# A change to a kernel

A Trainium2 kernel in Tile for eight cores. Each change is traced through the code before it is run; then its result is given, and at the end why.

## The inputs

From the reference program:

~~~python
D_MODEL = 1024
BATCH = 1
SEQ = 256
DEPTH = 2
HEAD_DIM = 64
MLA_HEADS = 6
MLA_NOPE = 64
MLA_ROPE = 32
MLA_V = 64
MLA_Q_RANK = 256
MLA_KV_RANK = 128
ROPE_THETA = 10000.0
MLA_Q_BLOCK = 128
MOBA_HEADS = 6
MOBA_BLOCK = 256
MOBA_TOPK = 3
MOBA_Q_CHUNK = 32
DIL_PATTERNS = ((128, 1), (512, 4), (2048, 16))
DIL_GROUP_HEADS = 4
DIL_HEADS = DIL_GROUP_HEADS * len(DIL_PATTERNS)
N_ALIBI = DIL_HEADS + MOBA_HEADS
N_BRANCHES = 3
D_FF = 2816
NORM_EPS = 1e-6
NEG_INF = -1e30
MLA_IN = MLA_Q_RANK + MLA_KV_RANK + MLA_ROPE
MOBA_IN = 3 * MOBA_HEADS * HEAD_DIM
DIL_IN = 3 * DIL_HEADS * HEAD_DIM
GATE_IN = N_BRANCHES * D_MODEL
IN_COLS = MLA_IN + MOBA_IN + DIL_IN + GATE_IN
MLA_OUT = MLA_HEADS * MLA_V
MOBA_OUT = MOBA_HEADS * HEAD_DIM
DIL_OUT = DIL_GROUP_HEADS * HEAD_DIM
kernel_name = 'hybrid_mla_moba_dilated_block'
_drawn_inputs = setup_float32
def setup_float32(seed: int = 0) -> dict:
    key = jax.random.key(0)
    ks = jax.random.split(key, 20)
    def nrm(k, shape, fan_in):
        return jax.random.normal(k, shape, jnp.float32) * (fan_in ** -0.5)
    def gain(k, shape):
        return 1.0 + 0.01 * jax.random.normal(k, shape, jnp.float32)
    return {
        'x': jax.random.normal(ks[0], (BATCH, SEQ, D_MODEL), jnp.float32),
        'ffn1_norm': gain(ks[1], (DEPTH, D_MODEL)),
        'ffn1_w_gate': nrm(ks[2], (DEPTH, D_MODEL, D_FF), D_MODEL),
        'ffn1_w_up': nrm(ks[3], (DEPTH, D_MODEL, D_FF), D_MODEL),
        'ffn1_w_down': nrm(ks[4], (DEPTH, D_FF, D_MODEL), D_FF),
        'mix_norm': gain(ks[5], (DEPTH, D_MODEL)),
        'w_in': nrm(ks[6], (DEPTH, D_MODEL, IN_COLS), D_MODEL),
        'q_norm': gain(ks[7], (DEPTH, MLA_Q_RANK)),
        'w_uq': nrm(ks[8], (DEPTH, MLA_Q_RANK, MLA_HEADS * (MLA_NOPE + MLA_ROPE)), MLA_Q_RANK),
        'kv_norm': gain(ks[9], (DEPTH, MLA_KV_RANK)),
        'w_ukv': nrm(ks[10], (DEPTH, MLA_KV_RANK, MLA_HEADS * (MLA_NOPE + MLA_V)), MLA_KV_RANK),
        'w_br_mla': nrm(ks[11], (DEPTH, MLA_OUT, D_MODEL), MLA_OUT),
        'w_br_moba': nrm(ks[12], (DEPTH, MOBA_OUT, D_MODEL), MOBA_OUT),
        'w_br_dil': nrm(ks[13], (DEPTH, DIL_OUT, D_MODEL), DIL_OUT),
        'w_out': nrm(ks[14], (DEPTH, D_MODEL, D_MODEL), D_MODEL),
        'ffn2_norm': gain(ks[15], (DEPTH, D_MODEL)),
        'ffn2_w_gate': nrm(ks[16], (DEPTH, D_MODEL, D_FF), D_MODEL),
        'ffn2_w_up': nrm(ks[17], (DEPTH, D_MODEL, D_FF), D_MODEL),
        'ffn2_w_down': nrm(ks[18], (DEPTH, D_FF, D_MODEL), D_FF),
        'final_norm': gain(ks[19], (D_MODEL,)),
    }
def setup_float32(seed=0):
    import zlib
    import numpy as np
    out = dict(_drawn_inputs(seed))
    spreads = {}
    factors = {'ffn1_norm': 8.0,
     'mix_norm': 8.0,
     'q_norm': 8.0,
     'kv_norm': 8.0,
     'ffn2_norm': 8.0,
     'final_norm': 5.682}
    for name, (base, spread) in spreads.items():
        noise = np.random.default_rng([zlib.crc32(name.encode()), seed]).standard_normal(out[name].shape)
        drawn = base * np.exp(spread * noise) if base else spread * noise
        out[name] = jnp.asarray(drawn.astype(out[name].dtype))
    for name, factor in factors.items():
        out[name] = (out[name] * factor).astype(out[name].dtype)
    return out
def setup_inputs():
    return {k: jnp.asarray(v).astype(jnp.bfloat16) for k, v in setup_float32(0).items()}
~~~

## The kernel

This version passes the check below. Parts that the changes do not touch are left out, as marked.

~~~python
import numpy as np
import ml_dtypes
import concourse.bass as bass
from concourse import mybir
F32 = mybir.dt.float32
F16 = mybir.dt.float16
BF = mybir.dt.bfloat16
I32 = mybir.dt.int32
A = mybir.AluOpType
AF = mybir.ActivationFunctionType
AX = mybir.AxisListType.X
NCORE = 8
GROUPS = [list(range(8))]
T = 128
# ... lines 15 to 20 stand in the diff
    return {
        "ffn1_w_gate": col, "ffn1_w_up": col, "ffn1_w_down": col,
        "ffn2_w_gate": col, "ffn2_w_up": col, "ffn2_w_down": col,
        "w_br_mla": col, "w_br_moba": col, "w_br_dil": col, "w_out": col,
    }
class Cols:
    def __init__(self):
        self.n = 0
        self.at = {}
    def add(self, name, width):
        self.at[name] = (self.n, self.n + width)
        self.n += width
def _tables():
    bf = ml_dtypes.bfloat16
    slopes = (2.0 ** (-8.0 * np.arange(1, 19, dtype=np.float32) / 18)).astype(np.float32)
# ... lines 36 to 47 stand in the diff
    offs = np.zeros((8, 16), np.int32)
    inv = 10000.0 ** (-np.arange(0, 32, 2, dtype=np.float32) / 32)
    ang = pos[:, None].astype(np.float32) * inv[None, :]
    cos, sin = np.cos(ang).T.astype(np.float32), np.sin(ang).T.astype(np.float32)
    cos, sin = np.concatenate([cos, cos]), np.concatenate([sin, sin])
    for r in range(8):
        B = lambda n: tb[r][:, cb.at[n][0]:cb.at[n][1]]
        Fl = lambda n: tf[r][:, cf.at[n][0]:cf.at[n][1]]
        mla = r in (4, 5)
        for u in range(3):
            ok = dist >= 0
            if mla:
                b = np.where(ok, 0.0, NEG)
            else:
                if r < 4:
                    s = slopes[u * 4 + r]
                    ok = [ok & (dist <= 128), ok & (dist % 4 == 0), ok & (dist % 16 == 0)][u]
                else:
                    s = slopes[12 + 3 * (r - 6) + u]
                b = np.where(ok, -s * dist, NEG)
            b = b.astype(np.float32)
            hi = b.astype(bf).astype(np.float32)
            lo = np.where(b > -1e29, b - hi, 0.0)
            B("bh0")[:, u * 128:(u + 1) * 128] = hi[:128, :128]
            B("bl0")[:, u * 128:(u + 1) * 128] = lo[:128, :128]
# ... lines 73 to 103 stand in the diff
        for u in range(3):
            for v in range(3):
# ... lines 106 to 117 stand in the diff
            k = [c + 768 for c in q]
            v = [c + 1536 for c in q]
        elif r >= 6:
            q = [M0 + (3 * (r - 6) + u) * 64 for u in range(3)]
            k = [c + 384 for c in q]
            v = [c + 768 for c in q]
        if mla:
# ... lines 125 to 128 left out
        offs[r, 9] = 288 * (r - 4) if mla else 0
        offs[r, 10] = 384 * (r - 4) if mla else 0
    return tb.astype(bf), tf, offs, cb.at, cf.at
def kernel(tc, ins, outs):
# ... lines 133 to 137 left out
    id_np = np.eye(128, dtype=np.float32)
    idb_d = nc.inline_tensor(id_np.astype(ml_dtypes.bfloat16), name="tabidb")
    idh_d = nc.inline_tensor(id_np.astype(np.float16), name="tabidh")
    from contextlib import ExitStack
    with ExitStack() as es:
        cpool = es.enter_context(tc.sbuf_pool(name="const", bufs=1))
# ... lines 144 to 153 stand in the diff
        def wdma(out, in_):
            i = nc.sync.dma_start(out=out, in_=in_)
            ins_ = i.ins
            if len(chain) >= 3:
                tc.add_manual_dep(ins_, chain[-3].name,
# ... lines 159 to 162 left out
        idb = cpool.tile([128, 128], BF, name="idb")
        idh = cpool.tile([128, 128], F16, name="idh")
        nrm = cpool.tile([128, 128], BF, name="nrm")
        tb = cpool.tile([128, tb_np.shape[2]], BF, name="tb")
        tf = cpool.tile([128, tf_np.shape[2]], F32, name="tf")
        ot_off = cpool.tile([1, 16], I32, name="ot")
        xin = [work.tile([128, 1024], BF, name=f"xin{s}", tag="out_t") for s in STREAMS]
        xo_in = cpool.tile([128, 2, 128], BF, name="xo_in")
        x3 = ins["x"][0].rearrange("(s p) d -> p s d", p=128)
        for s in STREAMS:
# ... lines 173 to 175 left out
        rows = {}
        n = 0
        for v in ("ffn1_norm", "mix_norm", "ffn2_norm", "final_norm", "q_norm", "kv_norm"):
            src = ins[v].rearrange("(c f) -> c f", f=128) if v == "final_norm" else ins[v].rearrange("l (c f) -> (l c) f", f=128)
            k = src.shape[0]
            nc.scalar.dma_start(out=nrm[n:n + k, :], in_=src)
            rows[v] = n
            n += k
        for i, v in enumerate(("ffn1_norm", "mix_norm", "ffn2_norm")):
            for l in range(2):
                rows[v, l] = i * 2 + l
        rows["final"] = 6
# ... lines 188 to 190 left out
        nc.scalar.dma_start(out=idh[:], in_=idh_d[:, :])
        W = [dict(), dict()]
        def load_ffn(l, f):
            wg = wpool.tile([128, 8, 352], BF, name="wg", tag="wg", bufs=3)
            wu = wpool.tile([128, 8, 352], BF, name="wu", tag="wu", bufs=3)
            wda = wpool.tile([128, 8, 2, 128], BF, name="wda", tag="wda", bufs=3)
            wdb = wpool.tile([96, 8, 128], BF, name="wdb", tag="wdb", bufs=3)
            g = ins[f"{f}_w_gate"][l].rearrange("(c p) d -> p c d", p=128)
# ... lines 199 to 204 stand in the diff
                wdma(wda[:, r:r + 4], d[r:r + 4, :256].rearrange("r (p c) d -> p r c d", c=2))
            wdma(wdb[:], d[:, 256:].rearrange("r p d -> p r d"))
            W[l][f] = (wg, wu, wda, wdb)
        def tbs(n):
            return tb[:, CB[n][0]:CB[n][1]]
        def tfs(n, p0=0, p1=128):
            return tf[p0:p1, CF[n][0]:CF[n][1]]
# ... lines 212 to 216 left out
        def load_tb():
            h = tb_np.shape[2] // 2
            wdma(tb[:, :h], tb_d[bass.ds(pid, 1)].rearrange("o p f -> (o p) f")[:, :h])
            wdma(tb[:, h:], tb_d[bass.ds(pid, 1)].rearrange("o p f -> (o p) f")[:, h:])
        def load_mix(l):
            w = {}
            w1 = wpool.tile([128, 8, 9, 64], BF, name="w1", tag="w1", bufs=2)
# ... lines 224 to 229 left out
            wuq = wpool.tile([128, 2, 288], BF, name="wuq", tag="wuq", bufs=2)
            wdma(wuq[:], ins["w_uq"][l].rearrange("(c p) d -> p c d", p=128)[:, :, bass.ds(offs[9], 288)])
            wkv = wpool.tile([128, 3, 128], BF, name="wkv", tag="wkv", bufs=2)
            wdma(wkv[:].rearrange("p u e -> p (u e)"), ins["w_ukv"][l][:, bass.ds(offs[10], 384)])
            if l == 0:
                load_tb()
            bra = wpool.tile([128, 8, 128], BF, name="bra", tag="bra", bufs=2)
            brb = wpool.tile([64, 8, 128], BF, name="brb", tag="brb", bufs=2)
# ... lines 238 to 245 left out
            wo = wpool.tile([128, 8, 128], BF, name="wo", tag="wo", bufs=2)
            wdma(wo[:], ins["w_out"][l].rearrange("(c p) d -> p c d", p=128))
            w.update(w1=w1, wgt=wgt, bra=bra, brb=brb, wo=wo, wuq=wuq, wkv=wkv)
            W[l]["mix"] = w
# ... lines 250 to 281 stand in the diff
        hrb = [rpool.tile([96, 8, T], F16, name=f"hrb{s}") for s in STREAMS]
        ara = [rpool.tile([128, 8, T], F16, name=f"ara{s}") for s in STREAMS]
# ... lines 284 to 291 stand in the diff
        nc.tensor.transpose(gps[:], nrm[:], idb[:])
        gT = cpool.tile([128, 128], F32, name="gT")
        nc.vector.tensor_copy(gT[:], gps[:])
        gsel = cpool.tile([128, 7, 8], F32, name="gsel")
        nc.vector.tensor_tensor(gsel[:], gT[:, :56].rearrange("p (v c) -> p v c", c=8),
                                tfs("one").unsqueeze(1).to_broadcast([128, 7, 8]), op=A.mult)
        gown = cpool.tile([128, 7], F32, name="gown")
        nc.vector.tensor_reduce(gown[:], gsel[:], axis=AX, op=A.add)
        load_tables()
        load_mix(0)
        load_ffn(0, "ffn2")
        load_ffn(1, "ffn1")
        load_mix(1)
        load_ffn(1, "ffn2")
        cc = es.enter_context(tc.collective(replica_groups=GROUPS, shared_outs=allr, sems=7 * 2 * 2 * 2))
        sem_i = [0]
        def bcast(dst, src, rep):
            sem = cc.sems[sem_i[0]]
# ... lines 310 to 483 stand in the diff
            m = work.tile([128, 3], F32, name="m")
# ... lines 485 to 493 stand in the diff
            nc.vector.tensor_tensor(mm[:], m[:].unsqueeze(1).to_broadcast([128, 3, 3]),
# ... lines 495 to 504 stand in the diff
            D = work.tile([128, 3], F32, name="D")
            nc.vector.tensor_reduce(D[:], dd[:], axis=AX, op=A.add)
# ... lines 507 to 513 stand in the diff
                for u in range(3):
                    nc.tensor.matmul(pt[:, u * T:(u + 1) * T], lhsT=p[:, u, kb * T:(kb + 1) * T], rhs=dg[:, u, :], start=True, stop=True)
                if kb == 0:
# ... lines 517 to 586 stand in the diff
                for c in range(4):
                    nc.tensor.transpose(xt[:, c * 128:(c + 1) * 128], X[s][:, hlf * 4 + c, :], idh[:])
                if hlf == 0:
                    nc.vector.tensor_scalar(ot[:, :512], xt[:], rs[:, 0:1], None, op0=A.mult)
                else:
                    nc.scalar.activation(ot[:, 512:], xt[:], AF.Copy, scale=rs[:, 0:1])
            nc.sync.dma_start(out=outs[0][0, s * T:(s + 1) * T, :], in_=ot[:])
~~~

## The check

Each version is built for the chip and then run in the instruction-level simulator with its race detector on. The run must end, and the outputs must be finite and agree with the reference within bounds. A version can fail by a data race, a semaphore race, a deadlock, NaN or inf, wrong values, a read of memory that it has not written, or a refusal by the build. The simulator fills memory that was never written with NaN and refuses most reads of bytes that still belong to an earlier tile. Tile gives a tile its slot at its first write; tiles of one tag take their slots in the order in which the code first writes them, while other ready work may be reordered; a deadlock over slots is found when the kernel is built.

## Change 1, to the kernel above

~~~diff
--- before.py
+++ after.py
@@ -15,6 +15,7 @@
 STREAMS = (0, 1)
 ALL8 = ("core_a", "core_b", "hbm")
 EPS = 1e-6
+ENGINES = {mybir.EngineType.PE, mybir.EngineType.Activation, mybir.EngineType.DVE}
 NEG = -1e30
 def input_shard_spec():
     col = (None, None, ALL8)
@@ -36,12 +37,11 @@
     pos = np.arange(256)
     dist = (pos[:, None] - pos[None, :]).astype(np.float32)
     cb = Cols()
-    for n, w in (("bh0", 384), ("bl0", 384), ("bh1", 768), ("bl1", 768), ("iq", 576), ("ik2", 288), ("ik3", 288),
-                 ("ik3r", 32), ("iv1", 192), ("iv4", 192), ("oq", 128), ("ok", 128)):
+    for n, w in (("bh0", 384), ("bl0", 384), ("bh1", 768), ("bl1", 768), ("iq", 384), ("ik2", 192), ("ik3", 64),
+                 ("ikr", 96), ("ikrr", 96), ("iv1", 192), ("iv4", 192), ("oq", 1), ("ok", 1)):
         cb.add(n, w)
     cf = Cols()
-    for n, w in (("fm", 1), ("fa", 1), ("epsz", 1), ("qs", 1), ("pen", 9), ("flag", 9), ("eps", 1), ("forty", 1), ("one", 8),
-                 ("cq", 256), ("sq", 256), ("ck", 256), ("sk", 256)):
+    for n, w in (("fm", 1), ("epsz", 2), ("qs", 1), ("pen", 9), ("flag", 9), ("one", 8), ("rope", 1024)):
         cf.add(n, w)
     tb = np.zeros((8, 128, cb.n), np.float32)
     tf = np.zeros((8, 128, cf.n), np.float32)
@@ -73,31 +73,30 @@
             B("bh1")[:, u * 256:(u + 1) * 256] = hi[128:]
             B("bl1")[:, u * 256:(u + 1) * 256] = lo[128:]
         i64 = np.arange(64)
-        i32 = np.arange(32)
         i16 = np.arange(16)
         if not mla:
-            iq = B("iq").reshape(128, 2, 3, 96)
+            iq = B("iq").reshape(128, 2, 3, 64)
             iq[i64, 0, 0, i64] = 1
             iq[64 + i64, 0, 1, i64] = 1
             iq[i64, 1, 2, i64] = 1
-            ik2 = B("ik2").reshape(128, 3, 96)
+            ik2 = B("ik2").reshape(128, 3, 64)
             ik2[i64, 0, i64] = 1
             ik2[64 + i64, 1, i64] = 1
-            ik3 = B("ik3").reshape(128, 3, 96)
-            ik3[i64, 2, i64] = 1
+            B("ik3")[i64, i64] = 1
             B("iv1")[64 + i64, 128 + i64] = 1
             B("iv4")[np.arange(128), np.arange(128)] = 1
         else:
-            ik3 = B("ik3").reshape(128, 3, 96)
-            for u in range(3):
-                ik3[i32, u, 64 + i32] = 1
-            B("ik3r")[16 + i16, i16] = -1
-            B("ik3r")[i16, 16 + i16] = 1
+            ikr = B("ikr").reshape(128, 3, 32)
+            ikrr = B("ikrr").reshape(128, 3, 32)
+            for u in range(3):
+                ikr[i16, u, i16] = 1
+                ikr[16 + i16, u, 16 + i16] = 1
+                ikrr[16 + i16, u, i16] = -1
+                ikrr[i16, u, 16 + i16] = 1
             B("oq")[:] = 1.0 / 256
             B("ok")[:] = 1.0 / 128
         Fl("one")[:, r] = 1.0
         Fl("fm")[:] = 1.0 if mla else 0.0
-        Fl("fa")[:] = 0.0 if mla else 1.0
         Fl("epsz")[:] = EPS if mla else 1.0
         Fl("qs")[:] = 96 ** -0.5 if mla else 0.125
         joint = r < 4
@@ -106,12 +105,16 @@
                 on = joint or u == v
                 Fl("pen")[:, u * 3 + v] = 0.0 if on else NEG
                 Fl("flag")[:, u * 3 + v] = 1.0 if on else 0.0
-        Fl("eps")[:] = EPS
-        Fl("forty")[:] = 40.0
-        Fl("cq")[64:96] = cos * np.float32(96 ** -0.5)
-        Fl("sq")[64:96] = sin * np.float32(96 ** -0.5)
-        Fl("ck")[64:96] = cos
-        Fl("sk")[64:96] = sin
+        if mla:
+            rope = Fl("rope").reshape(128, 2, 4, 128)
+            for u in range(3):
+                for st in range(2):
+                    cs, sn = cos[:, st * 128:(st + 1) * 128], sin[:, st * 128:(st + 1) * 128]
+                    p = slice(u * 32, u * 32 + 32)
+                    rope[p, st, 0] = cs * np.float32(96 ** -0.5)
+                    rope[p, st, 1] = sn * np.float32(96 ** -0.5)
+                    rope[p, st, 2] = cs
+                    rope[p, st, 3] = sn
         D0, M0 = 1568, 416
         if r < 4:
             q = [D0 + (g * 4 + r) * 64 for g in range(3)]
@@ -144,10 +147,17 @@
         wpool = es.enter_context(tc.sbuf_pool(name="w", bufs=1))
         rpool = es.enter_context(tc.sbuf_pool(name="recv", bufs=1))
         work = es.enter_context(tc.sbuf_pool(name="work", bufs=2))
-        pp = es.enter_context(tc.psum_pool(name="ps", bufs=8))
+        pp = es.enter_context(tc.psum_pool(name="ps", bufs=6))
+        es.enter_context(tc.manual_schedule(engines=ENGINES))
         def psum(name):
             return pp.tile([128, 512], F32, name=name, tag="b")
-        nc.scalar.preload_act_table_set("natural_log_exp_and_others")
+        sbank = [es.enter_context(tc.psum_pool(name=f"pss{i}", bufs=1)).tile([128, 512], F32, name=f"sb{i}") for i in range(2)]
+        scount = [0]
+        def small(name):
+            i = scount[0] % 4
+            scount[0] += 1
+            return sbank[1][:, i * 128:(i + 1) * 128]
+        nc.scalar.preload_act_table_set("exp_and_others")
         pid = nc.sync.partition_id()
         pid_a = nc.scalar.partition_id()
         chain = []
@@ -199,6 +209,7 @@
             u = ins[f"{f}_w_up"][l].rearrange("(c p) d -> p c d", p=128)
             for c in range(0, 8, 4):
                 wdma(wg[:, c:c + 4, :], g[:, c:c + 4, :])
+            for c in range(0, 8, 4):
                 wdma(wu[:, c:c + 4, :], u[:, c:c + 4, :])
             d = ins[f"{f}_w_down"][l].rearrange("(r j) d -> r j d", r=8)
             for r in range(0, 8, 4):
@@ -250,32 +261,39 @@
         def build_mix(l):
             w = W[l]["mix"]
             wuq, wkv = w["wuq"], w["wkv"]
-            mq = wpool.tile([128, 2, 3, 96], BF, name="mq", tag="mq", bufs=2)
-            mqr = wpool.tile([128, 2, 3, 32], BF, name="mqr", tag="mqr", bufs=2)
-            mk2 = wpool.tile([128, 3, 96], BF, name="mk2", tag="mk2", bufs=2)
-            mv2 = wpool.tile([128, 3, 64], BF, name="mv2", tag="mv2", bufs=2)
-            nc.vector.scalar_tensor_tensor(mq[:].rearrange("p c u e -> p (c u e)"), wuq[:].rearrange("p c e -> p (c e)"),
-                                           tfs("fm"), tbs("iq"), op0=A.mult, op1=A.add)
+            mq = wpool.tile([128, 2, 3, 64], F16, name="mq", tag="mq", bufs=2)
+            mqr = wpool.tile([128, 2, 3, 32], F16, name="mqr", tag="mqr", bufs=2)
+            mqrr = wpool.tile([128, 2, 3, 32], F16, name="mqrr", tag="mqrr", bufs=2)
+            mk2 = wpool.tile([128, 3, 64], F16, name="mk2", tag="mk2", bufs=2)
+            mv2 = wpool.tile([128, 3, 64], F16, name="mv2", tag="mv2", bufs=2)
+            G = wpool.tile([128, 3], F32, name="G", tag="G", bufs=2)
+            r = rows["q_norm"] + 2 * l
+            nc.vector.tensor_scalar(G[:, 0:2], gT[:, r:r + 2], tfs("fm"), None, op0=A.mult)
+            r = rows["kv_norm"] + l
+            nc.vector.tensor_scalar(G[:, 2:3], gT[:, r:r + 1], tfs("fm"), None, op0=A.mult)
+            iq = tbs("iq").rearrange("p (c u e) -> p c u e", c=2, u=3)
             for c in range(2):
-                nc.vector.tensor_scalar(mqr[:, c, :, 0:16], mq[:, c, :, 80:96], -1.0, None, op0=A.mult)
-                nc.vector.tensor_copy(mqr[:, c, :, 16:32], mq[:, c, :, 64:80])
-            nc.vector.tensor_copy(mk2[:].rearrange("p u e -> p (u e)"), tbs("ik2"))
-            nc.vector.scalar_tensor_tensor(mk2[:, :, 0:64], wkv[:, :, 0:64], tfs("fm"),
-                                           tbs("ik2").rearrange("p (u e) -> p u e", u=3)[:, :, 0:64],
-                                           op0=A.mult, op1=A.add)
-            nc.vector.tensor_scalar(mv2[:], wkv[:, :, 64:128], tfs("fm"), None, op0=A.mult)
-            G = wpool.tile([128, 3], F32, name="G", tag="G", bufs=2)
-            for c in range(3):
-                r = rows["q_norm"] + 2 * l + c if c < 2 else rows["kv_norm"] + l
-                nc.vector.scalar_tensor_tensor(G[:, c:c + 1], gT[:, r:r + 1], tfs("fm"), tfs("fa"), op0=A.mult, op1=A.add)
-            w.update(mq=mq, mqr=mqr, mk2=mk2, mv2=mv2, G=G)
+                wq = wuq[:, c, :].rearrange("p (u e) -> p u e", u=3)
+                nc.vector.scalar_tensor_tensor(mq[:, c], wq[:, :, 0:64], G[:, c:c + 1], iq[:, c], op0=A.mult, op1=A.add)
+                nc.vector.tensor_scalar(mqr[:, c], wq[:, :, 64:96], G[:, c:c + 1], None, op0=A.mult)
+            nc.vector.scalar_tensor_tensor(mk2[:], wkv[:, :, 0:64], G[:, 2:3],
+                                           tbs("ik2").rearrange("p (u e) -> p u e", u=3), op0=A.mult, op1=A.add)
+            nc.vector.tensor_scalar(mv2[:], wkv[:, :, 64:128], G[:, 2:3], None, op0=A.mult)
+            m6 = mqr[:].rearrange("p c u e -> p (c u) e")
+            r6 = mqrr[:].rearrange("p c u e -> p (c u) e")
+            nc.vector.tensor_scalar(r6[:, :, 0:16], m6[:, :, 16:32], -1.0, None, op0=A.mult)
+            nc.vector.tensor_copy(r6[:, :, 16:32], m6[:, :, 0:16])
+            w.update(mq=mq, mqr=mqr, mqrr=mqrr, mk2=mk2, mv2=mv2)
         onesb = cpool.tile([128, 128], BF, name="onesb")
         nc.vector.memset(onesb[:], 1.0)
-        ones8 = cpool.tile([8, 128], F32, name="ones8")
-        nc.vector.memset(ones8[:], 1.0)
-        epst = cpool.tile([128, 2], F32, name="epst")
-        nc.vector.memset(epst[:, 0:1], EPS)
-        nc.vector.memset(epst[:, 1:2], 40.0)
+        onesh = cpool.tile([128, 128], F16, name="onesh")
+        nc.vector.memset(onesh[:], 1.0)
+        ones8 = cpool.tile([8, 1], F32, name="ones8")
+        nc.vector.memset(ones8[:], 1.0 / 1024)
+        mhalf = cpool.tile([128, 2], F32, name="mhalf")
+        nc.vector.memset(mhalf[:], -0.5)
+        id8 = cpool.tile([128, 128], F16, name="id8")
+        id2 = cpool.tile([128, 128], F16, name="id2")
         xr = [[rpool.tile([128, 8, T], F16, name=f"xr{s}{i}") for i in range(2)] for s in STREAMS]
         sr = [[rpool.tile([8, T], F32, name=f"sr{s}{i}") for i in range(2)] for s in STREAMS]
         hra = [rpool.tile([128, 8, 2, T], F16, name=f"hra{s}") for s in STREAMS]
@@ -284,8 +302,10 @@
         arb = [rpool.tile([64, 8, T], F16, name=f"arb{s}") for s in STREAMS]
         mr = [rpool.tile([128, 8, T], F16, name=f"mr{s}") for s in STREAMS]
         allr = [t[:] for s in STREAMS for t in (*xr[s], *sr[s], hra[s], hrb[s], ara[s], arb[s], mr[s])]
-        xo = [cpool.tile([128, T], F32, name=f"xo{s}") for s in STREAMS]
-        KT = cpool.tile([96, 3, 256], F16, name="KT")
+        xhi = [cpool.tile([128, T], F16, name=f"xhi{s}") for s in STREAMS]
+        xlo = [cpool.tile([128, T], F16, name=f"xlo{s}") for s in STREAMS]
+        KN = cpool.tile([64, 3, 256], F16, name="KN")
+        KR = cpool.tile([96, 256], F16, name="KR")
         V = cpool.tile([128, 2, 192], F16, name="V")
         load_ffn(0, "ffn1")
         gps = pp.tile([128, 128], BF, name="gps", tag="b")
@@ -310,174 +330,205 @@
             sem_i[0] += 1
             inc = cc.remote_dma_broadcast_einops(dst, src, remote_sem=sem, repeat=rep)
             cc.wait_inc(sem, inc, acquire=[dst])
-        def rstd_row(ss_ap, scale, name):
-            ln = work.tile([128, T], F32, name=f"ln{name}", tag="lnr")
-            nc.scalar.activation(ln[:], ss_ap, AF.Ln, bias=epst[:, 0:1], scale=scale)
-            R = work.tile([128, T], F32, name=f"R{name}", tag="R", bufs=4)
-            nc.scalar.activation(R[:], ln[:], AF.Exp, scale=-0.5)
-            return R
+        warm = sbank[0][:, 256:384]
+        def keep_warm(n):
+            for _ in range(n):
+                nc.tensor.matmul(warm, lhsT=onesb[:], rhs=idb[:], start=True, stop=True)
         X = [None, None]
         R = [None, None]
-        for s in STREAMS:
+        rcol = [None, None]
+        def rstd_col(v, eps, k, name):
+            r = work.tile([128, k], F32, name=f"rc{name}", tag=f"rc{name}", bufs=4)
+            nc.vector.tensor_scalar(r[:], v, eps, None, op0=A.add)
+            nc.gpsimd.tensor_tensor(r[:], r[:], mhalf[:, :k], op=A.pow)
+            return r
+        def spread(col, P, tag, bufs):
+            dg = work.tile([128, 128], F16, name="dgr", tag="dgr", bufs=3)
+            nc.vector.tensor_scalar(dg[:], idh[:], col, None, op0=A.mult)
+            def finish():
+                o = small("sp")
+                nc.tensor.matmul(o[:P], lhsT=onesh[:, :P], rhs=dg[:], start=True, stop=True)
+                r = work.tile([P, T], F32, name=f"sp{tag}", tag=tag, bufs=bufs)
+                nc.scalar.copy(r[:], o[:P])
+                return r
+            return finish
+        def stats_col(s):
+            rt = small("rt")
+            nc.tensor.matmul(rt[:, 0:1], lhsT=ST[s][:], rhs=ones8[:], start=True, stop=True)
+            rcol[s] = rstd_col(rt[:, 0:1], EPS, 1, f"x{s}")
+        ST = [None, None]
+        xcount = [0, 0]
+        nc.vector.tensor_scalar(id8[:], idh[:], 0.125, None, op0=A.mult)
+        nc.vector.tensor_scalar(id2[:], idh[:], 2.0, None, op0=A.mult)
+        def init_x(s):
+            sqx = work.tile([128, 1024], BF, name="sqx", tag="sqx", bufs=1)
+            ssc = work.tile([128, 1], F32, name="ssc", tag="ssc")
+            nc.scalar.activation(sqx[:], xin[s][:], AF.Square, scale=1.0 / 32, accum_out=ssc[:])
+            rcol[s] = rstd_col(ssc[:], EPS, 1, f"x{s}")
             xg = xr[s][1]
-            sqx = work.tile([128, 8, T], BF, name="sqx", tag="sqx", bufs=1)
             for hlf in range(2):
                 xt = pp.tile([128, 4, T], BF, name="xt", tag="b")
                 for c in range(4):
                     nc.tensor.transpose(xt[:, c, :], xin[s][:, (hlf * 4 + c) * 128:(hlf * 4 + c + 1) * 128], idb[:])
-                nc.scalar.activation(sqx[:, hlf * 4:hlf * 4 + 4, :], xt[:], AF.Square)
                 nc.vector.tensor_tensor(xg[:, hlf * 4:hlf * 4 + 4, :], xt[:],
                                         gT[:, hlf * 4:hlf * 4 + 4].unsqueeze(2).to_broadcast([128, 4, T]), op=A.mult)
-            ss = psum("ss0")
-            for c in range(8):
-                nc.tensor.matmul(ss[:, :T], lhsT=onesb[:], rhs=sqx[:, c, :], start=c == 0, stop=c == 7)
-            R[s] = rstd_row(ss[:, :T], 1.0 / 1024, "i")
             X[s] = xg
             xp = pp.tile([128, T], BF, name="xp", tag="b")
             nc.tensor.transpose(xp[:], xo_in[:, s, :], idb[:])
-            nc.vector.tensor_copy(xo[s][:], xp[:])
-        xcount = [0, 0]
+            nc.vector.tensor_copy(xhi[s][:], xp[:])
+            nc.vector.memset(xlo[s][:], 0.0)
         def update_x(s, y, coef, grow):
-            nc.vector.scalar_tensor_tensor(xo[s][:], y, coef, xo[s][:], op0=A.mult, op1=A.add)
             xs = work.tile([128, T], F16, name="xs", tag="xs", bufs=4)
-            nc.vector.tensor_scalar(xs[:], xo[s][:], gown[:, grow:grow + 1], None, op0=A.mult)
+            nc.vector.tensor_scalar(xs[:], y[:], gown[:, grow:grow + 1], coef, op0=A.mult, op1=A.mult)
             sq = work.tile([128, T], BF, name="sqo", tag="sqo", bufs=4)
-            nc.scalar.activation(sq[:], xo[s][:], AF.Square)
+            nc.scalar.activation(sq[:], y[:], AF.Square, scale=coef)
             i = xcount[s] % 2
             xcount[s] += 1
             bcast(xr[s][i][:], xs[:], "R p f -> S p R f")
-            pst = psum("pst")
+            pst = small("pst")
             nc.tensor.matmul(pst[0:1, :T], lhsT=onesb[:, 0:1], rhs=sq[:], start=True, stop=True)
             st = work.tile([1, T], F32, name="st", tag="st", bufs=4)
             nc.scalar.copy(st[:], pst[0:1, :T])
             bcast(sr[s][i][:], st[:], "R p f -> S (R p) f")
             X[s] = xr[s][i]
-            return sr[s][i]
-        def recv_R(s, st):
-            ss = psum("ss")
-            nc.tensor.matmul(ss[:, :T], lhsT=ones8[:], rhs=st[:], start=True, stop=True)
-            R[s] = rstd_row(ss[:, :T], 1.0 / 1024, "r")
-        def sigmoid_of(a, shape, name):
-            t = work.tile(shape, F32, name=f"sg{name}", tag=f"sg{name}")
-            nc.scalar.activation(t[:], a, AF.Relu, bias=epst[:shape[0], 1:2])
-            nc.scalar.activation(t[:], t[:], AF.Exp, bias=epst[:shape[0], 1:2], scale=-1.0)
-            nc.scalar.activation(t[:], t[:], AF.Ln, bias=1.0)
-            nc.scalar.activation(t[:], t[:], AF.Exp, scale=-1.0)
-            return t
-        def ffn_up(l, f, s):
+            ST[s] = sr[s][i]
+            nc.scalar.activation(xhi[s][:], y[:], AF.Copy, scale=coef)
+            nc.vector.scalar_tensor_tensor(xlo[s][:], y[:], coef, xhi[s][:], op0=A.mult, op1=A.subtract)
+        def seed_y(s, ident):
+            y = sbank[0][:, s * T:(s + 1) * T]
+            nc.tensor.matmul(y[:], lhsT=ident[:], rhs=xhi[s][:], start=True, stop=False)
+            nc.tensor.matmul(y[:], lhsT=ident[:], rhs=xlo[s][:], start=False, stop=False)
+            return y
+        def ffn_up(l, f, s, first=False):
             wg, wu, wda, wdb = W[l][f]
             x = X[s]
+            pa, pu = psum("pa"), psum("pu")
+            def chunk(w, p, c):
+                lh = w[:, :, 0:256].rearrange("p k (j c) -> p k c j", c=2)[:, :, c, :] if c < 2 else w[:, :, 256:352]
+                for k in range(8):
+                    nc.tensor.matmul(p[:128 if c < 2 else 96, c * T:(c + 1) * T], lhsT=lh[:, k, :], rhs=x[:, k, :],
+                                     start=k == 0, stop=k == 7)
+            chunk(wg, pa, 0)
+            if not first:
+                stats_col(s)
+            mk = spread(rcol[s][:], 128, "R", 4)
+            chunk(wg, pa, 1)
+            chunk(wu, pu, 0)
+            R[s] = mk()
+            chunk(wu, pu, 1)
             for grp in range(2):
-                nch, P = (2, 128) if grp == 0 else (1, 96)
-                pa, pu = psum("pa"), psum("pu")
-                for w, p in ((wg, pa), (wu, pu)):
-                    for c in range(nch):
-                        for k in range(8):
-                            if grp == 0:
-                                lh = w[:, k, 0:256].rearrange("p (j c) -> p c j", c=2)[:, c, :]
-                            else:
-                                lh = w[:, k, 256:352]
-                            nc.tensor.matmul(p[:P, c * T:(c + 1) * T], lhsT=lh, rhs=x[:, k, :], start=k == 0, stop=k == 7)
+                nch, P, c0 = (2, 128, 0) if grp == 0 else (1, 96, 2)
+                if grp == 1:
+                    chunk(wg, pa, 2)
+                    chunk(wu, pu, 2)
                 Rb = R[s][:P].unsqueeze(1).to_broadcast([P, nch, T])
                 sh = [P, nch, T]
                 av = work.tile(sh, F32, name="av", tag=f"av{grp}")
-                nc.vector.tensor_tensor(av[:], pa[:P, :nch * T].rearrange("p (c t) -> p c t", c=nch), Rb, op=A.mult)
-                sg = sigmoid_of(av[:], sh, f"f{grp}")
-                uv = work.tile(sh, F32, name="uv", tag=f"uv{grp}")
-                nc.vector.tensor_tensor(uv[:], pu[:P, :nch * T].rearrange("p (c t) -> p c t", c=nch), Rb, op=A.mult)
-                nc.vector.scalar_tensor_tensor(uv[:], av[:], 0.0625, uv[:], op0=A.mult, op1=A.mult)
+                th = work.tile(sh, F32, name="th", tag=f"th{grp}")
+                ar = work.tile(sh, F32, name="ar", tag=f"ar{grp}")
                 h = work.tile(sh, F16, name="h", tag=f"h{grp}")
-                nc.vector.tensor_tensor(h[:], uv[:], sg[:], op=A.mult)
+                nc.vector.tensor_tensor(av[:], pa[:P, c0 * T:(c0 + nch) * T].rearrange("p (c t) -> p c t", c=nch), Rb, op=A.mult)
+                nc.scalar.activation(th[:], av[:], AF.Tanh, scale=0.5)
+                nc.vector.tensor_tensor(ar[:], av[:], Rb, op=A.mult)
+                nc.vector.scalar_tensor_tensor(ar[:], th[:], 1.0, ar[:], op0=A.add, op1=A.mult)
+                nc.vector.scalar_tensor_tensor(h[:], pu[:P, c0 * T:(c0 + nch) * T].rearrange("p (c t) -> p c t", c=nch),
+                                               1.0 / 32, ar[:], op0=A.mult, op1=A.mult)
                 if grp == 0:
                     bcast(hra[s][:], h[:], "R p c f -> S p R c f")
                 else:
                     bcast(hrb[s][:], h[:, 0, :], "R p f -> S p R f")
         def ffn_down(l, f, s, grow):
             wg, wu, wda, wdb = W[l][f]
-            y = psum("y")
+            y = seed_y(s, id8)
             for c in range(2):
                 for r in range(8):
-                    nc.tensor.matmul(y[:, :T], lhsT=wda[:, r, c, :], rhs=hra[s][:, r, c, :],
-                                     start=(c == 0 and r == 0), stop=False)
+                    nc.tensor.matmul(y[:], lhsT=wda[:, r, c, :], rhs=hra[s][:, r, c, :], start=False, stop=False)
             for r in range(8):
-                nc.tensor.matmul(y[:, :T], lhsT=wdb[:, r, :], rhs=hrb[s][:, r, :], start=False, stop=r == 7)
-            return update_x(s, y[:, :T], 8.0, grow)
+                nc.tensor.matmul(y[:], lhsT=wdb[:, r, :], rhs=hrb[s][:, r, :], start=False, stop=r == 7)
+            update_x(s, y, 8.0, grow)
+        st_ = [dict(), dict()]
         def mix_a(l, s):
             w = W[l]["mix"]
             x = X[s]
             w1 = w["w1"]
-            Rr = R[s]
             za, zb = psum("za"), psum("zb")
-            blocks = [(0, 2), (2, 2), (4, 2), (6, 1), (7, 2)]
-            for c, (b0, nb) in enumerate(blocks):
-                P = nb * 64
-                o = za[:P, c * T:(c + 1) * T] if c < 3 else zb[:P, (c - 3) * T:(c - 2) * T]
+            def chunk(c, b0):
+                o = za[:, c * T:(c + 1) * T] if c < 3 else zb[:, (c - 3) * T:(c - 2) * T]
                 for k in range(8):
-                    nc.tensor.matmul(o, lhsT=w1[:, k, b0:b0 + nb, :].rearrange("p b e -> p (b e)"), rhs=x[:, k, :], start=k == 0, stop=k == 7)
-            zr = work.tile([128, 3, T], F32, name="zr", tag="f3", bufs=2)
-            nc.vector.tensor_tensor(zr[:], za[:, :3 * T].rearrange("p (c t) -> p c t", c=3),
-                                    Rr[:].unsqueeze(1).to_broadcast([128, 3, T]), op=A.mult)
+                    nc.tensor.matmul(o, lhsT=w1[:, k, b0:b0 + 2, :].rearrange("p b e -> p (b e)"), rhs=x[:, k, :],
+                                     start=k == 0, stop=k == 7)
+            chunk(0, 0)
+            stats_col(s)
+            mk = spread(rcol[s][:], 128, "R", 4)
+            chunk(1, 2)
+            chunk(2, 4)
+            R[s] = mk()
+            yield
+            chunk(3, 6)
+            chunk(4, 7)
+            z = work.tile([128, 5, T], F16, name="z")
+            nc.vector.tensor_tensor(z[:, 0:3, :], za[:, :3 * T].rearrange("p (c t) -> p c t", c=3),
+                                    R[s][:].unsqueeze(1).to_broadcast([128, 3, T]), op=A.mult)
             sq = work.tile([128, 3, T], BF, name="zsq")
-            nc.scalar.activation(sq[:], zr[:], AF.Square)
-            z = work.tile([128, 5, T], F16, name="z")
-            nc.vector.tensor_tensor(z[:64, 3, :], zb[:64, 0:T], Rr[:64], op=A.mult)
-            nc.vector.tensor_tensor(z[:, 4, :], zb[:, T:2 * T], Rr[:], op=A.mult)
-            ss = psum("zss")
-            nc.tensor.matmul(ss[:, 0:T], lhsT=tbs("oq"), rhs=sq[:, 0, :], start=True, stop=False)
-            nc.tensor.matmul(ss[:, 0:T], lhsT=tbs("oq"), rhs=sq[:, 1, :], start=False, stop=True)
-            nc.tensor.matmul(ss[:, T:2 * T], lhsT=tbs("ok"), rhs=sq[:, 2, :], start=True, stop=True)
-            rz = work.tile([128, 2, T], F32, name="rz")
-            nc.scalar.activation(rz[:].rearrange("p c t -> p (c t)"), ss[:, :2 * T], AF.Ln, bias=tfs("epsz"))
-            nc.scalar.activation(rz[:], rz[:], AF.Exp, scale=-0.5)
-            for c in range(3):
-                nc.vector.scalar_tensor_tensor(z[:, c, :], zr[:, c, :], w["G"][:, c:c + 1], rz[:, 0 if c < 2 else 1, :],
-                                               op0=A.mult, op1=A.mult)
-            q, q2, kk, k2, vv = psum("q"), psum("q2"), psum("kk"), psum("k2"), psum("vv")
+            nc.scalar.activation(sq[:], z[:, 0:3, :], AF.Square)
+            nc.vector.tensor_tensor(z[:, 3:5, :], zb[:, :2 * T].rearrange("p (c t) -> p c t", c=2),
+                                    R[s][:].unsqueeze(1).to_broadcast([128, 2, T]), op=A.mult)
+            st_[s].update(z=z, sq=sq)
+        def mix_c(l, s):
+            w = W[l]["mix"]
+            z, sq = st_[s]["z"], st_[s]["sq"]
+            ts = slice(s * T, (s + 1) * T)
+            q, qr, kk, vv = psum("q"), psum("qr"), psum("kk"), psum("vv")
             for u in range(3):
                 for c in range(2):
-                    nc.tensor.matmul(q[:96, u * T:(u + 1) * T], lhsT=w["mq"][:, c, u, :], rhs=z[:, c, :], start=c == 0, stop=c == 1)
-            for u in range(3):
+                    nc.tensor.matmul(q[:64, u * T:(u + 1) * T], lhsT=w["mq"][:, c, u, :], rhs=z[:, c, :], start=c == 0, stop=c == 1)
+            zs = small("zs")
+            nc.tensor.matmul(zs[:, 0:1], lhsT=sq[:, 0, :], rhs=tbs("oq"), start=True, stop=False)
+            nc.tensor.matmul(zs[:, 0:1], lhsT=sq[:, 1, :], rhs=tbs("oq"), start=False, stop=True)
+            nc.tensor.matmul(zs[:, 1:2], lhsT=sq[:, 2, :], rhs=tbs("ok"), start=True, stop=True)
+            rr = work.tile([128, 2], F32, name="rr", tag="rr", bufs=4)
+            nc.vector.tensor_tensor(rr[:], zs[:, 0:2], tfs("epsz"), op=A.add)
+            nc.gpsimd.tensor_tensor(rr[:], rr[:], mhalf[:], op=A.pow)
+            QN = work.tile([64, 3, T], F16, name="QN")
+            nc.scalar.activation(QN[:].rearrange("p u t -> p (u t)"), q[:64, :3 * T], AF.Copy, scale=tfs("qs", 0, 64))
+            for i, m in enumerate((w["mqr"], w["mqrr"])):
                 for c in range(2):
-                    nc.tensor.matmul(q2[64:96, u * T:(u + 1) * T], lhsT=w["mqr"][:, c, u, :], rhs=z[:, c, :], start=c == 0, stop=c == 1)
-            ik3 = tbs("ik3").rearrange("p (u e) -> p u e", u=3)
-            for u in range(3):
-                nc.tensor.matmul(kk[:96, u * T:(u + 1) * T], lhsT=w["mk2"][:, u, :], rhs=z[:, 2, :], start=True, stop=False)
-                nc.tensor.matmul(kk[:96, u * T:(u + 1) * T], lhsT=ik3[:64, u, :], rhs=z[:64, 3, :], start=False, stop=True)
-            nc.tensor.matmul(k2[64:96, :T], lhsT=tbs("ik3r")[:64], rhs=z[:64, 3, :], start=True, stop=True)
+                    nc.tensor.matmul(qr[:96, i * T:(i + 1) * T], lhsT=m[:, c].rearrange("p u e -> p (u e)"), rhs=z[:, c, :],
+                                     start=c == 0, stop=c == 1)
+            for i, m in enumerate((tbs("ikr"), tbs("ikrr"))):
+                nc.tensor.matmul(qr[:96, (2 + i) * T:(3 + i) * T], lhsT=m[:64], rhs=z[:64, 3, :], start=True, stop=True)
+            rt = work.tile([96, 4, T], F32, name="ropet", tag="ropet", bufs=1)
+            QR = work.tile([96, T], F16, name="QR")
+            nc.vector.tensor_tensor(rt[:].rearrange("p a t -> p (a t)"), qr[:96, :], tfs("rope", 0, 96)[:, s * 512:(s + 1) * 512], op=A.mult)
+            nc.vector.tensor_tensor(QR[:], rt[:, 0, :], rt[:, 1, :], op=A.add)
+            nc.vector.tensor_tensor(KR[:, ts], rt[:, 2, :], rt[:, 3, :], op=A.add)
+            for u in range(3):
+                o = kk[:64, u * T:(u + 1) * T]
+                nc.tensor.matmul(o, lhsT=w["mk2"][:, u, :], rhs=z[:, 2, :], start=True, stop=u < 2)
+                if u == 2:
+                    nc.tensor.matmul(o, lhsT=tbs("ik3")[:64], rhs=z[:64, 3, :], start=False, stop=True)
             nc.tensor.matmul(vv[:, :192], lhsT=z[:, 2, :], rhs=w["mv2"][:].rearrange("p u e -> p (u e)"), start=True, stop=False)
             nc.tensor.matmul(vv[:, :192], lhsT=z[:, 1, :], rhs=tbs("iv1"), start=False, stop=False)
             nc.tensor.matmul(vv[:, :192], lhsT=z[:, 4, :], rhs=tbs("iv4"), start=False, stop=True)
-            ts = slice(s * T, (s + 1) * T)
-            Q = work.tile([96, 3, T], F16, name="Q")
-            def rope(dst, src, rot, cn, sn):
-                t1 = work.tile([128, 3, T], F32, name="t1", tag="t1", bufs=1)
-                t2 = work.tile([128, 3, T], F32, name="t2", tag="t2", bufs=1)
-                nc.vector.tensor_tensor(t1[64:96], src[64:96, :3 * T].rearrange("p (u t) -> p u t", u=3),
-                                        tfs(cn, 64, 96)[:, ts].unsqueeze(1).to_broadcast([32, 3, T]), op=A.mult)
-                nr = 3 if rot is q2 else 1
-                nc.vector.tensor_tensor(t2[64:96, :nr], rot[64:96, :nr * T].rearrange("p (u t) -> p u t", u=nr),
-                                        tfs(sn, 64, 96)[:, ts].unsqueeze(1).to_broadcast([32, nr, T]), op=A.mult)
-                t2v = t2[64:96] if nr == 3 else t2[64:96, 0, :].unsqueeze(1).to_broadcast([32, 3, T])
-                nc.vector.tensor_tensor(dst, t1[64:96], t2v, op=A.add)
-            nc.scalar.activation(Q[0:64], q[:64, :3 * T].rearrange("p (u t) -> p u t", u=3), AF.Copy, scale=tfs("qs", 0, 64))
-            rope(Q[64:96], q, q2, "cq", "sq")
-            nc.scalar.copy(KT[0:64, :, ts], kk[:64, :3 * T].rearrange("p (u t) -> p u t", u=3))
-            rope(KT[64:96, :, ts], kk, k2, "ck", "sk")
-            nc.scalar.copy(V[:, s, :], vv[:, :192])
-            return Q
+            rks = spread(rr[:, 1:2], 64, "rks", 2)()
+            nc.vector.tensor_tensor(KN[:, :, ts], kk[:64, :3 * T].rearrange("p (u t) -> p u t", u=3),
+                                    rks[:].unsqueeze(1).to_broadcast([64, 3, T]), op=A.mult)
+            nc.scalar.activation(V[:, s, :], vv[:, :192], AF.Copy, scale=rr[:, 1:2])
+            st_[s].update(QN=QN, QR=QR, rr=rr)
         def mix_gates(l, s):
             w = W[l]["mix"]
             pg = psum("pg")
             for b in range(3):
                 for k in range(8):
                     nc.tensor.matmul(pg[:, b * T:(b + 1) * T], lhsT=w["wgt"][:, b, k, :], rhs=X[s][:, k, :], start=k == 0, stop=k == 7)
-            gv = work.tile([128, 3, T], F32, name="gv", tag="f3", bufs=2)
+            gv = work.tile([128, 3, T], F32, name="gv", tag="gv")
             nc.vector.tensor_tensor(gv[:], pg[:, :3 * T].rearrange("p (c t) -> p c t", c=3),
                                     R[s][:].unsqueeze(1).to_broadcast([128, 3, T]), op=A.mult)
-            return sigmoid_of(gv[:], [128, 3, T], "g")
-        def mix_att(l, s, Q):
+            nc.scalar.activation(gv[:], gv[:], AF.Tanh, scale=0.5)
+            st_[s]["g"] = gv
+        def mix_scores(l, s):
             Wd = T * (s + 1)
-            nb = s + 1
+            QN, QR, rr = st_[s]["QN"], st_[s]["QR"], st_[s]["rr"]
             bh = tbs(f"bh{s}").rearrange("p (u k) -> p u k", u=3)
             bl = tbs(f"bl{s}").rearrange("p (u k) -> p u k", u=3)
             sc = [psum("sc0"), psum("sc1")]
@@ -485,9 +536,10 @@
             def sl(u):
                 return sc[u // 2][:, (u % 2) * Wd:(u % 2) * Wd + Wd]
             for u in range(3):
-                nc.tensor.matmul(sl(u), lhsT=Q[:, u, :], rhs=KT[:, u, :Wd], start=True, stop=False)
-                nc.tensor.matmul(sl(u), lhsT=idb[:], rhs=bh[:, u, :], start=False, stop=False)
-                nc.tensor.matmul(sl(u), lhsT=idb[:], rhs=bl[:, u, :], start=False, stop=True)
+                nc.tensor.matmul(sl(u), lhsT=idb[:], rhs=bh[:, u, :], start=True, stop=False)
+                nc.tensor.matmul(sl(u), lhsT=idb[:], rhs=bl[:, u, :], start=False, stop=False)
+                nc.tensor.matmul(sl(u), lhsT=QR[u * 32:u * 32 + 32, :], rhs=KR[u * 32:u * 32 + 32, :Wd], start=False, stop=False)
+                nc.tensor.matmul(sl(u), lhsT=QN[:, u, :], rhs=KN[:, u, :Wd], start=False, stop=True)
             nc.vector.tensor_reduce(m[:, 0:2], sc[0][:, :2 * Wd].rearrange("p (u k) -> p u k", u=2), axis=AX, op=A.max)
             nc.vector.tensor_reduce(m[:, 2:3], sc[1][:, :Wd].rearrange("p (u k) -> p u k", u=1), axis=AX, op=A.max)
             mm = work.tile([128, 3, 3], F32, name="mm")
@@ -495,10 +547,12 @@
                                     tfs("pen").rearrange("p (u v) -> p u v", u=3), op=A.add)
             nm = work.tile([128, 3], F32, name="nm")
             nc.vector.tensor_reduce(nm[:], mm[:], axis=AX, op=A.max, negate=True)
+            nc.vector.tensor_scalar(nm[:], nm[:], rr[:, 0:1], None, op0=A.mult)
             p = work.tile([128, 3, 256], F16, name="p")
             den = work.tile([128, 3], F32, name="den")
             for u in range(3):
-                nc.scalar.activation(p[:, u, :Wd], sl(u), AF.Exp, bias=nm[:, u:u + 1], accum_out=den[:, u:u + 1])
+                nc.scalar.activation(p[:, u, :Wd], sl(u), AF.Exp, bias=nm[:, u:u + 1], scale=rr[:, 0:1], accum_out=den[:, u:u + 1])
+            yield
             dd = work.tile([128, 3, 3], F32, name="dd")
             nc.vector.tensor_tensor(dd[:], den[:].unsqueeze(1).to_broadcast([128, 3, 3]),
                                     tfs("flag").rearrange("p (u v) -> p u v", u=3), op=A.mult)
@@ -507,7 +561,11 @@
             nc.vector.reciprocal(D[:], D[:])
             dg = work.tile([128, 3, 128], F16, name="dg")
             for u in range(3):
-                nc.vector.tensor_scalar(dg[:, u, :], idb[:], D[:, u:u + 1], None, op0=A.mult)
+                nc.vector.tensor_scalar(dg[:, u, :], idh[:], D[:, u:u + 1], None, op0=A.mult)
+            st_[s].update(p=p, dg=dg)
+        def mix_pv(l, s):
+            nb = s + 1
+            p, dg = st_[s]["p"], st_[s]["dg"]
             pT = work.tile([128, 2, 3, T], F16, name="pT")
             for kb in range(nb):
                 pt = psum("pt")
@@ -517,70 +575,80 @@
                     nc.vector.tensor_copy(pT[:, kb].rearrange("p u t -> p (u t)"), pt[:, :3 * T])
                 else:
                     nc.scalar.copy(pT[:, kb].rearrange("p u t -> p (u t)"), pt[:, :3 * T])
-            o1, o2 = psum("o1"), psum("o2")
-            for u in range(3):
-                out = [o1[0:64, :T], o1[64:128, :T], o2[0:64, :T]][u]
+            yield
+            o = psum("o")
+            for u in range(3):
+                out = [o[0:64, :T], o[64:128, :T], o[0:64, T:2 * T]][u]
                 for kb in range(nb):
                     nc.tensor.matmul(out, lhsT=V[:, kb, u * 64:(u + 1) * 64], rhs=pT[:, kb, u, :], start=kb == 0, stop=kb == nb - 1)
             oa = work.tile([128, T], F16, name="oa")
             ob = work.tile([64, T], F16, name="ob")
-            nc.vector.tensor_copy(oa[:], o1[:, :T])
-            nc.scalar.copy(ob[:], o2[:64, :T])
+            nc.vector.tensor_copy(oa[:], o[:, :T])
+            nc.scalar.copy(ob[:], o[:64, T:2 * T])
             bcast(ara[s][:], oa[:], "R p f -> S p R f")
             bcast(arb[s][:], ob[:], "R p f -> S p R f")
-        def mix_br(l, s, sg):
+        def mix_br(l, s):
             w = W[l]["mix"]
             br = psum("br")
+            g = st_[s]["g"]
+            t = work.tile([128, 3, T], F32, name="brt", tag="brt")
+            mg = work.tile([128, T], F16, name="mg")
             for b, cores in ((0, (4, 5)), (1, (6, 7)), (2, (0, 1, 2, 3))):
                 o = br[:, b * T:(b + 1) * T]
                 for i, r in enumerate(cores):
                     nc.tensor.matmul(o, lhsT=w["bra"][:, r, :], rhs=ara[s][:, r, :], start=i == 0, stop=False)
                 for i, r in enumerate(cores):
                     nc.tensor.matmul(o, lhsT=w["brb"][:, r, :], rhs=arb[s][:, r, :], start=False, stop=i == len(cores) - 1)
-            t = work.tile([128, 3, T], F32, name="brt", tag="f3", bufs=2)
-            nc.vector.tensor_tensor(t[:], br[:, :3 * T].rearrange("p (c t) -> p c t", c=3), sg[:], op=A.mult)
-            nc.vector.tensor_tensor(t[:, 0, :], t[:, 0, :], t[:, 1, :], op=A.add)
-            mg = work.tile([128, T], F16, name="mg")
+                nc.vector.scalar_tensor_tensor(t[:, b, :], g[:, b, :], 1.0, o, op0=A.add, op1=A.mult)
+                if b == 1:
+                    nc.vector.tensor_tensor(t[:, 0, :], t[:, 0, :], t[:, 1, :], op=A.add)
             nc.vector.tensor_tensor(mg[:], t[:, 0, :], t[:, 2, :], op=A.add)
             bcast(mr[s][:], mg[:], "R p f -> S p R f")
         def mix_out(l, s, grow):
             w = W[l]["mix"]
-            y = psum("y")
+            y = seed_y(s, id2)
             for r in range(8):
-                nc.tensor.matmul(y[:, :T], lhsT=w["wo"][:, r, :], rhs=mr[s][:, r, :], start=r == 0, stop=r == 7)
-            return update_x(s, y[:, :T], 1.0, grow)
-        st = [None, None]
+                nc.tensor.matmul(y[:], lhsT=w["wo"][:, r, :], rhs=mr[s][:, r, :], start=False, stop=r == 7)
+            update_x(s, y, 0.5, grow)
+        def run(g):
+            for _ in g:
+                pass
+        for s in STREAMS:
+            init_x(s)
         for l in range(2):
-            if l:
-                for s in STREAMS:
-                    recv_R(s, st[s])
             for s in STREAMS:
-                ffn_up(l, "ffn1", s)
+                ffn_up(l, "ffn1", s, first=l == 0)
             build_mix(l)
             for s in STREAMS:
-                st[s] = ffn_down(l, "ffn1", s, rows["mix_norm", l])
-            Qs, sg = [None, None], [None, None]
+                ffn_down(l, "ffn1", s, rows["mix_norm", l])
+            a0, a1 = mix_a(l, 0), mix_a(l, 1)
+            run(a0)
+            next(a1)
+            mix_c(l, 0)
+            run(a1)
+            d0, d1 = mix_scores(l, 0), mix_scores(l, 1)
+            next(d0)
+            mix_c(l, 1)
+            run(d0)
+            mix_gates(l, 0)
+            e0, e1 = mix_pv(l, 0), mix_pv(l, 1)
+            next(e0)
+            next(d1)
+            run(e0)
+            mix_gates(l, 1)
+            run(d1)
+            run(e1)
             for s in STREAMS:
-                recv_R(s, st[s])
-                Qs[s] = mix_a(l, s)
-                mix_att(l, s, Qs[s])
+                mix_br(l, s)
             for s in STREAMS:
-                sg[s] = mix_gates(l, s)
+                mix_out(l, s, rows["ffn2_norm", l])
             for s in STREAMS:
-                mix_br(l, s, sg[s])
-            for s in STREAMS:
-                st[s] = mix_out(l, s, rows["ffn2_norm", l])
-            for s in STREAMS:
-                recv_R(s, st[s])
                 ffn_up(l, "ffn2", s)
             for s in STREAMS:
-                st[s] = ffn_down(l, "ffn2", s, rows["ffn1_norm", 1] if l == 0 else rows["final"])
+                ffn_down(l, "ffn2", s, rows["ffn1_norm", 1] if l == 0 else rows["final"])
         for s in STREAMS:
-            rt = psum("rt")
-            nc.tensor.matmul(rt[:, 0:1], lhsT=st[s][:], rhs=ones8[:, 0:1], start=True, stop=True)
-            rs = work.tile([128, 1], F32, name="rs")
-            nc.scalar.activation(rs[:], rt[:, 0:1], AF.Ln, bias=epst[:, 0:1], scale=1.0 / 1024)
-            nc.scalar.activation(rs[:], rs[:], AF.Exp, scale=-0.5)
+            stats_col(s)
+            rs = rcol[s]
             ot = work.tile([128, 1024], BF, name="out_t", tag="out_t")
             for hlf in range(2):
                 xt = pp.tile([128, 512], F16, name="xtf", tag="b")
~~~

### Trace

1. Hunks in order.
 - `ENGINES`: names PE, Activation and DVE.
 - Tables: `cb`/`cf` get new widths; `eps`, `forty`, `fa`, `cq`…`sk` go; `ikr`, `ikrr`, `rope` come.
 - Pools: `pp` drops to 6 banks, plus two one-bank tiles `sbank`; manual schedule on three engines; table set `exp_and_others`.
 - `load_ffn`: all `wg` loads go before `wu`.
 - `build_mix`: norm gains fold into F16 weights; `mqrr` is added.
 - Constants `onesh`, `mhalf`, `id8`, `id2`; `xo` becomes `xhi`/`xlo`; `KT` becomes `KN`/`KR`.
 - rstd by `pow` on GpSimd; `spread` through PE; tanh gates; residual seeded into PSUM.
 - Mix phases split into generators; score order and PV bank layout change; final stats use `stats_col`.

2. Tables. `Fl("rope").reshape(128, 2, 4, 128)` splits the last dimension of a column slice, so it stays a view and the assignments land. For u=2 the partitions are 64:96, each (32,128). The reader takes `[:, s*512:(s+1)*512]`, order cos·scale, sin·scale, cos, sin. `qr` is filled as `mqr`, `mqrr`, `ikr`, `ikrr`, the same order. `mqrr` has −second half, then first half; `ikrr` has −1 at `[16+i, u, i]` and +1 at `[i, u, 16+i]`. They agree. No printed line still uses a removed column name. The loads of `tf` are among lines left out.

3. PSUM space: 6 + 1 + 1 = 8 banks, exactly the eight that exist. `pa` and `pu` use 384 columns, `qr` 512, `sc0` at s=1 2·256 = 512. Each fits one bank.

4. Can the in-order engines lock on the six `b` slots? First writes in the mix run: za0, zb0, za1 (`next(a1)`), q, qr, kk, vv, zb1, sc0, sc1. At `vv` six tiles have been placed; za0 and zb0 were read at the end of `run(a0)`, earlier on DVE. za1 is still open, so at most za1, q, qr, kk, vv are live: five. zb1 takes a released slot. By `sc0` za1's reader in `run(a1)` has been issued. `kk` and `vv` wait for `spread(rr...)`, whose PE matmul goes into `sbank[1]` and needs no slot. Scores finish their reads before their `yield`. `pt`, `o`, `pg` each close quickly. No cycle forms.

5. SBUF tags across generators. `den` has two buffers for d0 and d1; `p`, `dg`, `QN`, `QR`, `z`, `gv` each hold two streams with two buffers. `R` and `rr` have four. `dgr` has three, and each `mk()` runs before another `spread` opens. `out_t` carries two inputs, then two outputs. `ropet` has one, consumed in the same call.

6. Accumulation bits. The Trainium skill's PSUM page says a first matmul clears the bits of its whole bank on the quadrants written. `seed_y` starts `y`, and `ffn_down` adds 24 matmuls with `start=False`; nothing else on PE writes `sbank[0]` meanwhile, since `keep_warm` is never called. Stream 1's seed clears bits only after stream 0's `stop`. In `zs` column 0's group closes before column 1 starts. In `o`, u=2 starts on partitions 0:64 after u=0 has stopped. `qr`, `kk` and `sc` groups are likewise sequential.

7. Engine overlap in a shared bank: PE writes `y` of stream 1 while ACT and DVE read stream 0. Both are slices of one tile, and Tile serializes a same-bank pair of engines within a tensor. That covers `small`, `br` and the `oa`/`ob` reads as well.

8. Row tiles. For u=2, `QR[64:96]` (K=32) writes `sc[1]`, then `QN` (partitions 0:64, K=64) writes the same columns. Could these disjoint rows collide? The PSUM page reports the error for different row tiles "of one tiling mode", and Tile gives TensorE pairs queue order only. Here the tile heights are 32 and 64, not one mode. For u=0 and u=1 the rows overlap QN's. `idb` is full height. The Trainium skill does not say what a change of mode does, so this remains the open risk.

9. FFN arithmetic: `av = pa·R`, `ar = av·R·(1+tanh(a/2))`, `h = pu/32·ar`, equal to silu·u/16; times 8 gives the half step as before. Seed 0.125·x times 8 returns x. Gates: (1+tanh)·o is twice sigmoid·o; `id2` and coefficient 0.5 match. `xlo = coef·y − xhi` keeps the remainder.

10. Attention arithmetic. In MLA cores q rstd enters as `scale=rr[:, 0:1]` in Exp and in `nm`; k rstd enters `KN` through `rks` and V by partition; k rope stays unnormalized. Elsewhere `oq`/`ok` are 0 and `epsz` is 1, so `rr` is 1; `rope` is 0, so QR and KR are finite zeros. −1e30 times a positive rr still vanishes in Exp. In `z`, block `(3, 6)` is now 128 wide; only rows :64 are used, and blocks 7 and 8 were already read by chunk 4.

11. First writes: `mhalf`, `ones8`, `onesh` are memset; `id8`, `id2` come from loaded `idh`; `xhi`, `xlo` are set in `init_x` before `seed_y`. KN/KR columns 128:256 are written by `mix_c(l, 1)` before `d1` starts, and `d0` reads only :128. `rcol` for the first pass is set by `init_x`; `ST` is set before `mix_a`.

12. Operands: every new DVE instruction has one PSUM tensor at most (`pu` with `ar`, `g` with `o`, `kk` with `rks`, `qr` with the table). GpSimd `pow` touches only SBUF. Exp and tanh share the loaded set. Whether `pow` is allowed there the Trainium skill does not say.

13. Remote buffers. Sends per stream and layer: 2+2+2+1+2+2+2 = 13; times 4 is 52 of 56 semaphores. `xr[s][1]`, filled locally, is overwritten remotely only after `mix_out`, which needs every core's `mr`; by then each core has sent its `hra`, computed from that `x`. `sr` alternates the same way, and `hra` reuse follows a full exchange of x.

14. Weighing: slots, bits, algebra and first writes close. The riskiest access is the u=2 pair in `sc[1]`, closed only by the differing tile heights; the `pow` operand is second. The forecast is that the version passes, with moderate doubt.

Verdict before the run: it passes the check (chance of passing: 66 in 100).

### Result

The version failed with a data race.

~~~text
concourse.bass_interp.WorkerRaceCondition: Worker process crashed during simulation: 1 (exit code 1), 2 (exit code 1), 3 (exit code 1), 4 (exit code 1), 5 (exit code 1), 6 (exit code 1), 7 (exit code 1), 8 (exit code 1)
Worker 1 raised bass_rust.PsumBankConflict: PSUM bank conflict (core 0): PE WRITE(sc0_845) and the earlier PE WRITE(sc0_845) both use PSUM bank 4, partitions 0-31, and nothing orders them: the earlier instruction is PE instruction #560 and engine PE is only synchronized with PE instructions through #522. PSUM collision: two Tensor Engine matmuls from different row tiles (stationary operands at SBUF partitions 0 and 32, tiling mode 32x128) write the same PSUM bank quadrant (partitions 0-127 and 0-127) without ordering. The PE array runs different row tiles of one tiling mode concurrently; on tr [cut]
Prior Instruction I-850 :  PE Matmult out=[dt.float32@sc0_845_set:[[512, 128], [1, 128]]] in=[dt.float16@KR_180_set:[[256, 32], [1, 128]], dt.float16@QR_806_set:[[128, 32], [1, 128]]] start_tensor_calc=False stop_tensor_calc=False tile_size=(32, 128) tile_position=(0, 0) ldweights=False  layer=timed_kernel
Current Instruction I-854 :  PE Matmult out=[dt.float32@sc0_845_set+128:[[512, 128], [1, 128]]] in=[dt.float16@KR_180_set+8192:[[256, 32], [1, 128]], dt.float16@QR_806_set+4096:[[128, 32], [1, 128]]] start_tensor_calc=False stop_tensor_calc=False tile_size=(32, 128) tile_position=(32, 0) ldweights=False  layer=timed_kernel
Prior Instruction Traceback:
File "kernel.py", line 630, in kernel
next(d0)
File "kernel.py", line 541, in mix_scores
nc.tensor.matmul(sl(u), lhsT=QR[u * 32:u * 32 + 32, :], rhs=KR[u * 32:u * 32 + 32, :Wd], start=False, stop=False)
~~~

## Trying a fix

The message names two writes of `sc0`: I-850, stationary `QR` at partitions 0:32, and I-854, at 32:64. Both are mode 32x128, and PE is synchronized only through #522, before the earlier write #560; the text is cut after that. In `mix_scores`, `sl(0)` and `sl(1)` share `sc[0]`. The new `QR[u * 32:u * 32 + 32, :]` line therefore writes one bank from two row tiles. The `QN`, `bh` and `bl` matmuls between them are queue order only. Step 8 compared `QR` with `QN`, never `QR` with `QR`. A repair must use one row tile, or one bank per row tile; three banks per stream would strain six slots. Zero-padding `QR` per u over 96 partitions gives one full-height tile. `sc[1]` has a single `QR` write; other short contractions start at partition 0.

~~~diff
--- before.py
+++ after.py
@@ -499,7 +499,9 @@
                 nc.tensor.matmul(qr[:96, (2 + i) * T:(3 + i) * T], lhsT=m[:64], rhs=z[:64, 3, :], start=True, stop=True)
             rt = work.tile([96, 4, T], F32, name="ropet", tag="ropet", bufs=1)
-            QR = work.tile([96, T], F16, name="QR")
+            QR = work.tile([96, 3, T], F16, name="QR")
+            nc.vector.memset(QR[:], 0.0)
             nc.vector.tensor_tensor(rt[:].rearrange("p a t -> p (a t)"), qr[:96, :], tfs("rope", 0, 96)[:, s * 512:(s + 1) * 512], op=A.mult)
-            nc.vector.tensor_tensor(QR[:], rt[:, 0, :], rt[:, 1, :], op=A.add)
+            for u in range(3):
+                nc.vector.tensor_tensor(QR[u * 32:u * 32 + 32, u, :], rt[u * 32:u * 32 + 32, 0, :], rt[u * 32:u * 32 + 32, 1, :], op=A.add)
             nc.vector.tensor_tensor(KR[:, ts], rt[:, 2, :], rt[:, 3, :], op=A.add)
             for u in range(3):
@@ -539,5 +541,5 @@
                 nc.tensor.matmul(sl(u), lhsT=idb[:], rhs=bh[:, u, :], start=True, stop=False)
                 nc.tensor.matmul(sl(u), lhsT=idb[:], rhs=bl[:, u, :], start=False, stop=False)
-                nc.tensor.matmul(sl(u), lhsT=QR[u * 32:u * 32 + 32, :], rhs=KR[u * 32:u * 32 + 32, :Wd], start=False, stop=False)
+                nc.tensor.matmul(sl(u), lhsT=QR[:, u, :], rhs=KR[:, :Wd], start=False, stop=False)
                 nc.tensor.matmul(sl(u), lhsT=QN[:, u, :], rhs=KN[:, u, :Wd], start=False, stop=True)
             nc.vector.tensor_reduce(m[:, 0:2], sc[0][:, :2 * Wd].rearrange("p (u k) -> p u k", u=2), axis=AX, op=A.max)
~~~

All three rope products now contract over 96 partitions from partition 0, so they share a row tile. The zeros remove the other heads' rows, and all 96 partitions of `KR` are written and finite, so the sums stay the same. Each DVE add keeps inputs and output in one quadrant. `QR` grows by 512 bytes per partition and buffer, 1 KiB in all. No PSUM slot is added. A later phase, never reached before, may still hide a fault; that is the main doubt. Chance of passing: 80 in 100.

The patched version passed the check.

The run confirms that zero-padded `QR`, read over 96 partitions, removes the reported conflict and keeps the outputs within bounds; the patched version was not run on a chip. The patch cures the fault: all three rope products use one row tile. It gives up the 32-row rope operands, and spends a memset, three adds in place of one, and 1 KiB per partition. The printed code shows no other place to mend.

## Why change 1 failed

The rule stands in the message and in the Trainium skill's PSUM page: two row tiles of one tiling mode may not write one bank and quadrant at the same time, and software has to order them. Disjoint columns do not help. The try named one row tile or one bank per row tile as the only repairs; by the rule a real ordering between the two writes would do as well.

Before the change, the score used `lhsT=Q[:, u, :]`, 96 rows from partition 0 for every head, so no second row tile arose.

The PSUM page reports error 1004 for such pairs on trn2. Here a `QN` matmul and two full-height `idb` matmuls stand between; whether they separate the pair on a chip is not run.

The trace in hindsight. Step 8 went wrong. It found the row-tile rule and then compared each `QR` matmul only with `QN` and `idb`: "Here the tile heights are 32 and 64, not one mode. For u=0 and u=1 the rows overlap QN's." The missing comparison was head against head: `sc[u // 2]` for u = 0, 1, 2 gives `sc[0]`, `sc[0]`, `sc[1]`, and `u * 32` gives partitions 0, 32, 64. Step 6 weighed the neighbouring `sc` groups for their accumulation bits, and no step weighed their row tiles against each other.

Step 14 therefore placed the risk in `sc[1]`, which holds one 32-row matmul per call of `mix_scores`.

The `pow` doubt of step 12 is not touched by the repair, and the patched version passed the simulator.

To carry over. When a change slices a matmul's stationary operand so that it takes a row tile of only part of the array, here 32 rows at partition 32u, list the start partition and the output bank and quadrants of every such matmul, and compare those of one tiling mode with each other, also across accumulation groups with disjoint columns. Two different row tiles of one tiling mode on one bank and quadrant need an ordering between them.
